# Transformer trunk: gated attention mixer and convolutional gated feed-forward layers

A Trainium2 kernel in Tile, and a series of changes to it. Each change is traced through the code, then its result is given.

Each layer normalises the activations `X` into split high and low parts `H`, runs an attention mixer with gates, and then a feed-forward part with a short convolution and a GELU gate. `product` and `seven` use three TensorE matmuls over high and low parts for each pair, and the blocks `up(j)` for `j` from 2 use seven half products on the sums in `S` instead of eight. The work is written as Python generators: `drive` runs a main generator beside a side one at a fixed ratio, and `chain` takes the next unit's preparing steps forward at each `"turn"`. Weights pass through rotating tiles of tags `wr`, `wh`, `wl`, `ql` and `ot`, results through PSUM banks of tags `ps`, `s`, `t` and `o`. Semaphores come from tracked reads and writes of each tile, and a tile that finds no free slot waits until an earlier tile of its tag has been read for the last time.

## The inputs

The reference program's inputs, by name, type and shape:

~~~text
x: float32 [1, 1024, 1024]
norm1: float32 [2, 1024]
w_in: float32 [2, 1024, 5120]
b_gate: float32 [2, 2048]
w_br: float32 [2, 512, 1024]
w_o: float32 [2, 1024, 1024]
norm2: float32 [2, 1024]
w_up: float32 [2, 1024, 5632]
conv_w: float32 [2, 3, 2816]
conv_b: float32 [2, 2816]
w_down: float32 [2, 2816, 1024]
norm_f: float32 [1024]
~~~

## The kernel

This version passes the check below. Parts that the changes do not touch are left out, as marked.

~~~python
import concourse.bass as bass
import concourse.tile as tile
from concourse import mybir
from concourse._compat import with_exitstack
from concourse.masks import make_identity
F32 = mybir.dt.float32
F32R = mybir.dt.float32r
I32 = mybir.dt.int32
BF16 = mybir.dt.bfloat16
AF = mybir.ActivationFunctionType
ALU = mybir.AluOpType
PSUM = bass.MemoryType.PSUM
DRAM = bass.MemoryType.DRAM
P = 128
T = 1024
D = 1024
KD = D // P
HF = 512
DFF = 2816
NF = DFF // P
W_A = 768
OFF_QA, OFF_KA, OFF_VA = 0, W_A, 2 * W_A
OFF_QB, OFF_KB, OFF_VB = 2304, 2560, 2816
OFF_G = 3072
SCALE = 0.125
FAR = 1e30
SLOPES = [2.0 ** (-8.0 * h / 12) for h in range(1, 13)]
EPS = 1e-6
GRP = 2
NRAW = 2
PT = 5
WARM = 6
RATE = (0.7, 0.85, 1.0, 0.9)
AHEAD = 200
def f32(ap):
    return ap.bitcast(F32)
@with_exitstack
def trunk_kernel(ctx, tc, x, norm1, w_in, b_gate, w_br, w_o, norm2, w_up, conv_w, conv_b, w_down, norm_f, out, depth=None, probe=None):
    nc = tc.nc
    act, dve, pe, pool = nc.scalar, nc.vector, nc.tensor, nc.gpsimd
    depth = depth or norm1.shape[0]
    xin, yout = x[0], out[0]
    cp = ctx.enter_context(tc.tile_pool(name="cp", bufs=1))
    sb = ctx.enter_context(tc.tile_pool(name="sb", bufs=1))
    ps = ctx.enter_context(tc.tile_pool(name="ps", bufs=2, space=PSUM))
    dr = ctx.enter_context(tc.tile_pool(name="dr", bufs=1, space=DRAM))
    ident = cp.tile([P, P], F32, name="ident")
    make_identity(nc, ident)
    ones = cp.tile([P, 1], F32, name="ones")
    pool.memset(ones, 1.0)
    eps = cp.tile([P, 1], F32, name="eps")
    pool.memset(eps, EPS)
    zero = cp.tile([P, 1], F32, name="zero")
    pool.memset(zero, 0.0)
    mask_b = cp.tile([P, P], BF16, name="mask_b")
    base0 = cp.tile([P, 256], BF16, name="base0")
    base2 = cp.tile([P, 256], BF16, name="base2")
    def masks():
        t = [sb.tile([P, 256], F32, tag="pt", bufs=PT, name=f"msk{i}") for i in range(3)]
# ... lines 60 to 66 left out
        rem = sb.tile([P, 256], I32, tag="pt", bufs=PT, name="rem")
# ... lines 68 to 72 left out
    g1 = cp.tile([P, 1, KD], F32, name="g1")
    g2 = cp.tile([P, 1, KD], F32, name="g2")
    bg = cp.tile([P, 1, 16], F32, name="bg")
    cw = cp.tile([P, 3, NF], F32, name="cw")
    cb = cp.tile([P, 1, NF], F32, name="cb")
    def columns(dst, src, raw):
        rows = src.shape[0] * (src.shape[1] // P)
        nc.sync.dma_start(raw[:rows, :], src.rearrange("a (c p) -> (a c) p", p=P))
        yield
        pt = ps.tile([P, 512], F32, tag="t", name="pt_c")
        pe.transpose(pt[:, :rows], raw[:rows, :], ident[:rows, :rows])
        dve.tensor_copy(dst.rearrange("p a c -> p (a c)"), pt[:, :rows])
    xs = [dr.tile([P, KD, HF], F32, name=f"xs{n}") for n in range(2)]
    gs = dr.tile([KD, 2, P, 2, HF], F32, name="gs")
    dn = [dr.tile([4, T], F32, name=f"dn{i}") for i in range(2)]
    df = [dr.tile([4, T], F32, name=f"df{i}") for i in range(2)]
    def bank(tag, name):
        return ps.tile([P, 512], F32, tag=tag, name=name)
    def small(name, dtype=F32):
        return sb.tile([P, 512], dtype, tag="pt", bufs=PT, name=name)
    def big(name, dtype=F32):
        return sb.tile([P, 2, T], dtype, tag="e8", bufs=6, name=name)
    def split(hi, lo, src):
        act.copy(hi, src)
        dve.tensor_tensor(lo, src, f32(hi), ALU.subtract)
    def weights(src, cols):
        per = 512 // cols
        got = []
        src = src.rearrange("(k p) n -> p k n", p=P)
        for r in range(0, KD, per):
            raw = sb.tile([P, per, cols], F32, tag="wr", bufs=NRAW, name="w_raw")
            nc.sync.dma_start(raw, src[:, r : r + per, :])
            hi = sb.tile([P, per, cols], F32R, tag="wh", bufs=4, name="w_hi")
            lo = sb.tile([P, per, cols], F32R, tag="wl", bufs=4, name="w_lo")
            split(hi, lo, raw)
            got += [(hi[:, i, :], lo[:, i, :]) for i in range(per)]
        return got
    def product(o, pairs, first=True, last=True):
        n = len(pairs)
        quantum = 2 * 512 // o.shape[-1]
        for i, ((lh, ll), (rh, rl)) in enumerate(pairs):
            pe.matmul(o, lh, rh, start=(first and i == 0), stop=False)
            pe.matmul(o, lh, rl, start=False, stop=False)
            pe.matmul(o, ll, rh, start=False, stop=(last and i == n - 1))
            if i % quantum == quantum - 1 and i < n - 1:
                yield
    def drive(side, main, ratio, lead=0):
        due = 0.0
        for _ in range(lead):
            next(main, 0)
        for _ in side:
            due += ratio
            while due >= 1.0:
                due -= 1.0
                if next(main, 0) == 0:
                    due = -1e9
        for _ in main:
            pass
    def relay(*units, primed=False):
        if not primed:
            next(units[0])
        for i, u in enumerate(units):
            if i + 1 < len(units):
                next(units[i + 1])
            yield from u
    class Dense:
        def __init__(self):
            self.main, self.fill, self.done = [], [], set()
            self.now = self.nxt = None
            self.due = 0.0
        def choose(self):
            if self.main and self.main[0][1] <= self.done:
                name, _, gen = self.main.pop(0)
            elif self.fill:
                name, gen = None, self.fill.pop(0)
            else:
                return None
            next(gen)
            return name, gen
        def step(self):
            while True:
                if self.now is None:
                    self.now = self.nxt or self.choose()
                    if self.now is None:
                        return False
                    self.nxt = self.choose()
                if next(self.now[1], 0) != 0:
                    return True
                self.done.add(self.now[0])
                self.now = None
        def advance(self, rate):
            self.due += rate
            while self.due >= 1.0:
                self.due -= 1.0
                if not self.step():
                    self.due = 0.0
        def until(self, names):
            while not set(names) <= self.done:
                assert self.step(), (names, self.done)
        def finish(self):
            while self.step():
                pass
# ... lines 175 to 194 left out
            def late(f=micro[-1][1], name=name):
                f()
                dense.done.add(name)
            nxt, nmicro = [], None
            pending = items[i + 1] if i + 1 < len(items) else None
            def begin():
                nonlocal pending, nxt, nmicro
                if pending and set(pending[1]) <= dense.done:
                    nxt, nmicro = pending[4]()
                    pending = None
# ... lines 205 to 230 left out
    H = [[None, None], [None, None]]
    def h_part(n, k):
        return H[n][0][:, k, :], H[n][1][:, k, :]
    def new_h(n):
        H[n] = [
            sb.tile([P, KD, HF], F32R, tag=f"hh{n}", name=f"hh{n}"),
            sb.tile([P, KD, HF], F32R, tag=f"hl{n}", name=f"hl{n}"),
        ]
    X = [None, None]
    def new_x(n):
        X[n] = sb.tile([P, KD, HF], F32, tag=f"x{n}", name=f"x{n}")
    ACC = [None, None]
    def norm_add(n, e):
        if e == 0:
            ACC[n] = sb.tile([P, 2, HF], F32, tag="ql", bufs=2, name="nrm")
        acc, sq = ACC[n][:, 0, :], ACC[n][:, 1, :]
        act.activation(sq if e else acc, X[n][:, e, :], AF.Square)
        if e:
            (dve if e % 3 == 2 else pool).tensor_tensor(acc, acc, sq, ALU.add)
    def norm(n, gain):
        acc = ACC[n][:, 0, :]
        ss = sb.tile([P, 8], F32, tag="ss", bufs=2, name="ss")
        yield
        tot = bank("t", "nrm_t")
        for c in range(4):
            pe.matmul(tot[:, c : c + 1], acc[:, c * P : (c + 1) * P], ones, start=True, stop=True, skip_group_check=True)
        yield
        act.activation(ss[:, 0:4], tot[:, 0:4], AF.Sqrt, bias=eps[:, 0:1], scale=1.0 / D)
        dve.reciprocal(ss[:, 4:8], ss[:, 0:4])
        yield
        rb = bank("t", "nrm_b")
        for c in range(4):
            pe.matmul(rb[:, c * P : (c + 1) * P], ss[:, 4 + c : 5 + c].to_broadcast([P, P]), ident, start=True, stop=True, skip_group_check=True)
        yield
        new_h(n)
        for e in range(KD):
            hf = small("hf")
            dve.scalar_tensor_tensor(hf, X[n][:, e, :], gain[:, e : e + 1], rb, ALU.mult, ALU.mult)
            hi, lo = H[n][0][:, e, :], H[n][1][:, e, :]
            act.copy(hi, hf)
            (pool if e % 2 else dve).tensor_tensor(lo, hf, f32(hi), ALU.subtract)
            if e < KD - 1:
                yield
    R = {}
    def values(key, l, off, tag, tiled):
        w = weights(w_in[l][:, off : off + 256], 256)
        yield
        vt = R[key] = sb.tile([P, 8, 4, P], F32R, tag=tag, name="v_" + tag)
        for m in range(4):
            o = bank("ps", "v_ps")
            for j in range(2):
                t = 2 * m + j
                n, c = t // 4, t % 4
                tok = slice(c, HF, 4) if tiled else slice(c * P, (c + 1) * P)
                pairs = []
                for k in range(KD):
                    hh, hl = h_part(n, k)
                    pairs.append(((hh[:, tok], hl[:, tok]), w[k]))
                yield from product(o[:, j * 256 : (j + 1) * 256], pairs)
                if j == 0:
                    yield
            ov = o.rearrange("p (j h c) -> p j h c", j=2, h=4)
            vv = vt[:, 2 * m : 2 * m + 2, :, :]
            act.copy(vv[:, :, :, 0:64], ov)
            dve.tensor_tensor(vv[:, :, :, 64:128], ov, f32(vv[:, :, :, 0:64]), ALU.subtract)
            yield
    def view(t, tiled, n):
        if tiled:
            return t.rearrange("p (r n j) -> p n r j", r=4, n=2)[:, n, :, :]
        return t[:, n * HF : (n + 1) * HF]
    def grid(o, tiled):
        return o.rearrange("p (j r) -> p r j", r=4) if tiled else o
    def keys_half(kt, w, n, tiled):
        o = bank("ps", "k_ps")
        yield from product(o, [(w[k], h_part(n, k)) for k in range(KD)])
        og = grid(o, tiled)
        ka, kb = view(kt[:, 0, :], tiled, n), view(kt[:, 1, :], tiled, n)
        act.copy(ka[0:64], og[0:64])
        act.copy(kb[64:128], og[64:128])
        dve.tensor_tensor(ka[64:128], og[0:64], f32(ka[0:64]), ALU.subtract)
        dve.tensor_tensor(kb[0:64], og[64:128], f32(kb[64:128]), ALU.subtract)
        yield
    def queries_half(q, w, n, tiled, scale):
        qt, ql = q
        o = bank("ps", "q_ps")
        yield from product(o, [(w[k], h_part(n, k)) for k in range(KD)])
        og = grid(o, tiled)
        qa, qb, qv = (view(a, tiled, n) for a in (qt[:, 0, :], qt[:, 1, :], ql))
        for q2, src in ((qa, og[0:64]), (qb, og[64:128])):
            act.mul(q2[0:64], src, scale)
            act.mul(q2[64:128], src, scale)
        dve.scalar_tensor_tensor(qv[0:64], og[0:64], scale, f32(qa[0:64]), ALU.mult, ALU.subtract)
        dve.scalar_tensor_tensor(qv[64:128], og[64:128], scale, f32(qb[64:128]), ALU.mult, ALU.subtract)
        yield
    def keys(key, l, off, tiled):
        w = weights(w_in[l][:, off : off + P], P)
        yield
        kt = R[key] = big("kt", F32R)
        for n in range(2):
            yield from keys_half(kt, w, n, tiled)
    def queries(key, l, off, tiled, scale):
        w = weights(w_in[l][:, off : off + P], P)
        yield
        q = R[key] = (big("qt", F32R), sb.tile([P, T], F32R, tag="ql", bufs=2, name="ql"))
        for n in range(2):
            yield from queries_half(q, w, n, tiled, scale)
    def keys_queries(kk, kq, l, offk, offq, scale):
        wk = weights(w_in[l][:, offk : offk + P], P)
        wq = weights(w_in[l][:, offq : offq + P], P)
        yield
        kt = R[kk] = big("kt", F32R)
        q = R[kq] = (big("qt", F32R), sb.tile([P, T], F32R, tag="ql", bufs=2, name="ql"))
        for n in range(2):
            yield from keys_half(kt, wk, n, False)
            yield from queries_half(q, wq, n, False, scale)
    def scores(o, s, q, k, qs, ks):
        qt, ql = q
        r = slice(64 * s, 64 * s + 64)
        pe.matmul(o, qt[:, s, qs], k[:, s, ks], start=True, stop=False, skip_group_check=True)
        pe.matmul(o, ql[r, qs], k[r, s, ks], start=False, stop=True, skip_group_check=True)
    def parts(src, n, name):
        hi, lo = small(name + "h", F32R), small(name + "l", F32R)
        with tc.high_priority(offset=AHEAD):
            split(hi[:, :n], lo[:, :n], src[:, :n])
        return hi, lo
    def fold(dst, o):
        n = o.shape[-1]
        tmp = small("fold")
        with tc.high_priority(offset=AHEAD):
            act.copy(tmp[0:64, :n], o[64:128, :])
            dve.tensor_tensor(dst, o[0:64, :], tmp[0:64, :n], ALU.add)
    def stick_item(pr, s, qp):
        if "ob" not in R:
            R["ob"] = big("ob")
        q, k, vt, ob = R["qb", pr], R["kb", pr], R["vb"], R["ob"]
        hd = 2 * pr + s
        rows, st, shared = {}, {}, {}
        def score(a):
            i = 2 * qp + a
            L = P * (i + 1)
            bt = rows[a] = sb.tile([P, T], F32, tag="p4", bufs=4, name="beta")
# ... lines 372 to 385 left out
        def blocks(kb):
            return [(j, a) for j in range(2) for a in range(2) if kb + j <= 2 * qp + a]
        def turn(kb):
            tp = bank("t", "sb_t")
            todo = blocks(kb)
            for c, (j, a) in enumerate(todo):
                pe.transpose(tp[:, c * P : c * P + P], rows[a][:, (kb + j) * P : (kb + j + 1) * P], ident)
            shared[kb] = parts(tp, len(todo) * P, "sb")
# ... lines 394 to 413 left out
    def near_item(pr, s):
        if s == 0:
            R["st0", pr] = sb.tile([P, 2, 2, 8], F32, tag="st0", bufs=2, name="st0")
# ... lines 417 to 421 left out
        def score(m):
            if m == 0:
                shared["bias"] = sb.tile([P, 512], F32, tag="bias", name="bias0")
                dve.tensor_scalar(shared["bias"][:, 0:256], base0, SLOPES[slot], None, ALU.mult)
            if m % 2 == 0:
                got[m // 2] = sb.tile([P, T], F32, tag="p4", bufs=4, name="p0")
# ... lines 428 to 435 left out
            for b, c, zz in todo:
# ... lines 437 to 439 left out
                act.activation(pp, pp, AF.Exp, bias=nm, scale=-1.0, accum_out=st[:, 1, s, b : b + 1])
        def turn(i, some):
            tp = bank("t", "t0")
            w = 0
            for kb, bs in some:
                for b in bs:
                    col = 256 * (b % 4) + (P if b == kb else 0)
                    pe.transpose(tp[:, w * P : (w + 1) * P], got[b // 4][:, col : col + P], ident)
                    w += 1
            shared[i] = parts(tp, w * P, "p0")
        def apply(i, some, n, first, last):
# ... lines 451 to 466 left out
            if last:
                fold(on[64 * s : 64 * s + 64, pr, n * HF : (n + 1) * HF], o)
                if s == 1 and n == 1:
                    tp = bank("t", "st0_t")
                    pe.transpose(tp[0:32, 0:P], st.rearrange("p a s b -> p (a s b)"), ident)
                    row = sb.tile([32, P], F32, tag="pt", bufs=PT, name="st0_r")
# ... lines 473 to 489 left out
    def tok_view(d):
        return d.rearrange("c (n j r) -> j c n r", n=2, r=4)
    def far_item(pr, s, r, share):
        slot = 2 * pr + s
        qk = [(R["q1", pr], R["k1", pr]), (R["q2", pr], R["k2", pr])]
        if s == 0 and r == 0:
            R["st1", pr] = sb.tile([P, 2, 2, 2, 4], F32, tag="st1", bufs=2, name="st1")
# ... lines 497 to 499 left out
        def score():
            if r == 0:
                bias = share["bias"] = sb.tile([P, 2, 256], F32, tag="bias", name="bias1")
# ... lines 503 to 505 left out
            pt = shared["p"] = sb.tile([P, T], F32, tag="p4", bufs=4, name="p1")
# ... lines 507 to 511 left out
            for n in range(2):
# ... lines 513 to 519 left out
                act.activation(flat, flat, AF.Exp, bias=nm, scale=-1.0, accum_out=st[:, 1, s, n, r : r + 1])
        def turn(g):
            pt = shared["p"]
            tp = bank("t", "t1")
            pe.transpose(tp[:, 0:P], pt[:, P * g : P * g + P], ident)
            pe.transpose(tp[:, P : 2 * P], pt[:, 256 + 256 * g : 384 + 256 * g], ident)
            pe.transpose(tp[:, 2 * P : 3 * P], pt[:, 384 + 256 * g : 512 + 256 * g], ident)
            shared[g] = parts(tp, 384, "p1")
        def apply(g):
# ... lines 529 to 535 left out
            if r % 2 == 1 and g == 1:
                if R["ot", pr] is None:
                    R["ot", pr] = sb.tile([P, T], F32, tag="ot", name="ot")
# ... lines 539 to 542 left out
    def join(pr):
        st, on, ot = R["st1", pr], R["on"], R["ot", pr]
        sn = sb.tile([P, 2, 2, 2, 4], F32, tag="sn", bufs=1, name="sn")
        nc.sync.dma_start(sn.rearrange("j a s n r -> j (a s) n r"), tok_view(dn[pr]))
        nat, far_ = (t.rearrange("j a s n r -> j a (s n r)") for t in (sn, st))
        w = sb.tile([P, 6, 16], F32, tag="sw", bufs=1, name="sw")
        f = sb.tile([P, 2, 16], F32, tag="sf", bufs=1, name="sf")
# ... lines 550 to 560 left out
        fn = sb.tile([P, T], F32, tag="p4", bufs=4, name="fn")
        ft = sb.tile([P, T], F32, tag="p4", bufs=4, name="ft")
# ... lines 563 to 571 left out
    def gate(l, c):
        ab, e = c % 2, c // 2
        cc = ab * KD + e
        w = weights(w_in[l][:, OFF_G + cc * P : OFF_G + (cc + 1) * P], P)
        yield
        for n in range(2):
            o = bank("ps", "g_ps")
            yield from product(o, [(w[k], h_part(n, k)) for k in range(KD)])
            t = small("gt")
            act.activation(t, o, AF.Identity, bias=bg[:, 0, cc : cc + 1])
            nc.sync.dma_start(gs[e, n, :, ab, :], t)
            yield
    def wo_chunk(l, n, e):
        w = weights(w_o[l][:, e * P : (e + 1) * P], P)
        yield
        o = bank("ps", "o_ps")
        yield from product(o, [(w[k], h_part(n, k)) for k in range(KD)])
        dve.tensor_tensor(X[n][:, e, :], X[n][:, e, :], o, ALU.add)
        norm_add(n, e)
        yield
    def residual_in():
        for n in range(2):
            for c in range(4):
                xr = sb.tile([P, T], F32, tag="ql", bufs=2, name="xr")
                t0 = n * HF + c * P
                nc.sync.dma_start(xr, xin[t0 : t0 + P, :])
                for e0 in (0, 4):
                    yield
                    tp = bank("ps", "x_t")
                    for e in range(4):
                        pe.transpose(tp[:, e * P : (e + 1) * P], xr[:, (e0 + e) * P : (e0 + e + 1) * P], ident)
                    act.copy(X[n][:, e0 : e0 + 4, c * P : (c + 1) * P], tp.rearrange("p (e t) -> p e t", e=4))
    def mixer(l, pending):
        R.clear()
        if l == 0:
            masks()
        vectors = setup(l)
        next(vectors)
        if l == 0:
            head = relay(values("vb", l, OFF_VB, "x0", False), keys_queries(("kb", 0), ("qb", 0), l, OFF_KB, OFF_QB, SCALE))
        else:
            head = relay(keys_queries(("kb", 0), ("qb", 0), l, OFF_KB, OFF_QB, SCALE), values("vb", l, OFF_VB, "x0", False))
        drive(pending, head, 2.0 if l == 0 else 0.7, 0 if l == 0 else 4)
        for _ in vectors:
            pass
        dense = Dense()
        dense.fill = [gate(l, c) for c in range(16)]
        def kq(name, pr, after, off, tiled, scale):
            offk, offq = (OFF_KB, OFF_QB) if name == "b" else (OFF_KA, OFF_QA)
            return [
                (None, after, keys(("k" + name, pr), l, offk + off, tiled)),
                (name + str(pr), after, queries(("q" + name, pr), l, offq + off, tiled, scale)),
            ]
        dense.main = [
            *kq("b", 1, set(), P, False, SCALE),
            ("v0", set(), values("v0", l, OFF_VA, "x1", False)),
            *kq("0", 0, {"B07s"}, 0, False, -SCALE),
            *kq("0", 1, {"B17s"}, P, False, -SCALE),
            ("v1", {"B17"}, values("v1", l, OFF_VA + 256, "x0", True)),
            *kq("1", 0, {"N01s"}, 256, True, -SCALE),
            *kq("2", 0, {"N11s"}, 512, True, -SCALE),
            ("v2", {"N11"}, values("v2", l, OFF_VA + 512, "x1", True)),
            *kq("1", 1, {"T07s"}, 256 + P, True, -SCALE),
            *kq("2", 1, {"T07s"}, 512 + P, True, -SCALE),
# ... lines 636 to 667 left out
        def gate_in(i):
            if i < len(todo):
                n, e = todo[i]
                gt = gts[i] = sb.tile([P, 2, HF], F32, tag="p4", bufs=4, name="gin")
                nc.sync.dma_start(gt, gs[e, n])
                act.activation(gt, gt, AF.Sigmoid)
        def branch_in(i):
            if i < len(todo):
                e, wb = todo[i][1], big("br_w", F32R)
                for q in range(2):
                    raw = sb.tile([P, 2, 256], F32, tag="wr", bufs=NRAW, name="br_raw")
                    nc.sync.dma_start(raw, w_br[l].rearrange("(k p) n -> p k n", p=P)[:, 2 * q : 2 * q + 2, e * P : (e + 2) * P])
                    split(*(wb[:, h, 512 * q : 512 * q + 512].rearrange("p (k n) -> p k n", k=2) for h in range(2)), raw)
                wbs.append([[wb[:, h, 512 * q : 512 * q + 512].rearrange("p (k n) -> p k n", k=2) for h in range(2)] for q in range(2)])
        def merged(n, e, m):
            split(H[n][0][:, e, :], H[n][1][:, e, :], m)
# ... lines 684 to 690 left out
        for i, (n, e) in enumerate(todo):
# ... lines 692 to 694 left out
            if e % 2 == 0:
                wb = wbs.pop(0)
                branch_in(i + 2)
            gt = gts.pop(i)
            ec = slice((e % 2) * P, (e % 2 + 1) * P)
            for ab, nm in enumerate("ab"):
                o = bank("st"[ab], "br_ps")
                (wh, wl), (xh, xl) = wb[ab], oh[nm]
                for _ in product(o, [((wh[:, c, ec], wl[:, c, ec]), (xh[:, c, sl], xl[:, c, sl])) for c in range(2)]):
                    pass
                with tc.high_priority(offset=AHEAD):
                    dve.tensor_tensor(gt[:, ab, :], gt[:, ab, :], o, ALU.mult)
            m = small("mrg")
            pool.tensor_tensor(m, gt[:, 0, :], gt[:, 1, :], ALU.add)
            late.append((n, e, m))
            if len(late) > 1:
                merged(*late.pop(0))
            gate_in(i + 3)
            next(residual, None)
        merged(*late.pop(0))
        for _ in residual:
            pass
        drive(norm(0, g2[:, 0, :]), relay(*wo, primed=True), 2.5, 36)
        return norm(1, g2[:, 0, :])
    def ffn(l, pending, final):
        G, W, S = {}, {}, {}
        def conv(j, n, o, halo):
            tap = [cw[:, i, j : j + 1] for i in range(3)]
            c = small("cv")
            act.activation(c, o, AF.Identity, bias=cb[:, 0, j : j + 1], scale=tap[2])
            dve.scalar_tensor_tensor(c[:, 1:], o[:, 0 : HF - 1], tap[1], c[:, 1:], ALU.mult, ALU.add)
            dve.scalar_tensor_tensor(c[:, 2:], o[:, 0 : HF - 2], tap[0], c[:, 2:], ALU.mult, ALU.add)
            if n == 0:
                dve.tensor_copy(halo, o[:, HF - 2 : HF])
            else:
                dve.scalar_tensor_tensor(c[:, 0:1], halo[:, 1:2], tap[1], c[:, 0:1], ALU.mult, ALU.add)
                dve.scalar_tensor_tensor(c[:, 0:2], halo, tap[0], c[:, 0:2], ALU.mult, ALU.add)
            act.activation(c, c, AF.Gelu)
            return c
        def gated(j, n, c, v):
            dve.tensor_tensor(c, c, v, ALU.mult)
            sl = slice(n * HF, (n + 1) * HF)
            split(G[j][0][:, sl], G[j][1][:, sl], c)
        def begin(j):
            if j < NF - 2:
                G[j] = [sb.tile([P, T], F32R, tag="p4", bufs=4, name="g") for _ in range(2)]
            else:
                both = big("g", F32R)
                G[j] = [both[:, i, :] for i in range(2)]
        def chain(units):
            for _ in range(3):
                next(units[0])
            for i, u in enumerate(units):
                then = units[i + 1] if i + 1 < len(units) else iter(())
                next(then, None)
                for word in u:
                    if word == "turn":
                        next(then, None)
                    else:
                        yield
        def part(j, vv, n, w, cs, halo):
            o = bank("s" if vv else "ps", "u_ps")
            yield from product(o, [(w[k], h_part(n, k)) for k in range(KD)])
            if vv == 0:
                cs[n] = conv(j, n, o, halo)
            else:
                gated(j, n, cs[n], o)
            yield
        def up_weights(j, vv):
            return weights(w_up[l][:, vv * DFF + j * P : vv * DFF + (j + 1) * P], P)
        def up_plain(j, order, turns, extra):
            yield
            yield
            w = [up_weights(j, 0), up_weights(j, 1)]
            yield
            begin(j)
            halo, cs = sb.tile([P, 2], F32, tag="halo", bufs=2, name="halo"), {}
            for i, (vv, n) in enumerate(order):
                also = extra.get(i, iter(()))
                for _ in part(j, vv, n, w[vv], cs, halo):
                    next(also, None)
                    yield
                for _ in also:
                    pass
                if i in turns:
                    yield "turn"
        def half(n, k):
            return [(H[n][0][:, 4 * k + i, :], H[n][1][:, 4 * k + i, :]) for i in range(4)]
        def sums_1():
            for t in (3, 1, 2):
                hi, lo = big("t_hi", F32R), big("t_lo", F32R)
                S[t] = [tuple(x.rearrange("p a (b c) -> p (a b) c", c=HF)[:, i, :] for x in (hi, lo)) for i in range(4)]
            for i in range(4):
                if i % 2 == 0:
                    b11s = sb.tile([P, 2, HF], F32, tag="ot", name="t_11")
                b12, t3 = bank("t", "t_12"), bank("o", "t_3")
                b22, b11 = sb.tile([P, HF], F32, tag="bias", name="t_22"), b11s[:, i % 2, :]
                pool.tensor_tensor(b22, *(f32(x) for x in half(1, 1)[i]), ALU.add)
                pool.tensor_tensor(b11, *(f32(x) for x in half(0, 0)[i]), ALU.add)
                dve.tensor_tensor(b12, *(f32(x) for x in half(1, 0)[i]), ALU.add)
                dve.tensor_tensor(t3, b22, b12, ALU.subtract)
                split(*S[3][i], t3)
                yield
                dve.tensor_tensor(b12, b12, b11, ALU.subtract)
                split(*S[1][i], b12)
                yield
                dve.tensor_tensor(b11, t3, b11, ALU.add)
                split(*S[2][i], b11)
                yield
        def sums_2():
            S[4] = half(1, 0)
            for i in range(4):
                t = sb.tile([P, HF], F32, tag="bias", name="t_21")
                pool.tensor_tensor(t, *(f32(x) for x in half(0, 1)[i]), ALU.add)
                for x in S[2][i]:
                    dve.tensor_tensor(t, t, f32(x), ALU.subtract)
                split(*S[4][i], t)
                yield
        def piece(src):
            hi = sb.tile([P, 512], F32R, tag="wh", bufs=4, name="w_hi")
            lo = sb.tile([P, 512], F32R, tag="wl", bufs=4, name="w_lo")
            split(hi, lo, src)
            return hi, lo
        def seven(o, w, b, first, last):
            for i, (rh, rl) in enumerate(b):
                c = slice(i * P, (i + 1) * P)
                pe.matmul(o, w[0][:, c], rh, start=(first and i == 0), stop=False, skip_group_check=True)
                pe.matmul(o, w[0][:, c], rl, start=False, stop=False, skip_group_check=True)
                pe.matmul(o, w[1][:, c], rh, start=False, stop=(last and i == 3), skip_group_check=True)
                if i == 1:
                    yield
        def up(j):
            def src(vv):
                return w_up[l][:, vv * DFF + j * P : vv * DFF + (j + 1) * P].rearrange("(k p) n -> p k n", p=P)
            ra = sb.tile([P, 2, 512], F32, tag="ql", bufs=2, name="up_a")
            nc.sync.dma_start(ra.rearrange("p a (k n) -> p (a k) n", n=P), src(0))
            rv = []
            for h in range(2):
                rv.append(sb.tile([P, 512], F32, tag="wr", bufs=NRAW, name="up_v"))
                nc.sync.dma_start(rv[h].rearrange("p (k n) -> p k n", n=P), src(1)[:, 4 * h : 4 * h + 4, :])
            a11, a12, a21, a22 = ra[:, 0, :], ra[:, 1, :], rv[0], rv[1]
            yield
            s3 = sb.tile([P, 512], F32, tag="bias", name="up_s")
            pool.tensor_tensor(s3, a11, a21, ALU.subtract)
            pool.tensor_tensor(a21, a21, a22, ALU.add)
            yield
            w1 = piece(a11)
            pool.tensor_tensor(a11, a21, a11, ALU.subtract)
            w6 = piece(a11)
            yield
            begin(j)
            halo = sb.tile([P, 2], F32, tag="halo", bufs=2, name="halo")
            c11, b1 = bank("ps", "u_c11"), bank("s", "u_p6")
            yield from seven(c11, w1, half(0, 0), True, True)
            u2 = small("u2")
            act.copy(u2, c11)
            w5 = piece(a21)
            yield
            yield from seven(b1, w6, S[2], True, True)
            dve.tensor_tensor(u2, u2, b1, ALU.add)
            w7 = piece(s3)
            yield "turn"
            yield
            b2, b3 = bank("ps", "u_c12"), bank("s", "u_c21")
            yield from seven(b2, w5, S[1], True, True)
            w2 = piece(a12)
            yield
            yield from seven(b3, w7, S[3], True, True)
            c22 = small("c22")
            dve.tensor_tensor(c22, u2, b3, ALU.add)
            dve.tensor_tensor(c22, c22, b2, ALU.add)
            pool.tensor_tensor(a12, a12, a11, ALU.subtract)
            w3 = piece(a12)
            yield
            yield from seven(c11, w2, half(0, 1), False, True)
            ca = conv(j, 0, c11, halo)
            w4 = piece(a22)
            yield "turn"
            yield
            yield from seven(b2, w3, half(1, 1), False, True)
            c12 = small("c12")
            dve.tensor_tensor(c12, u2, b2, ALU.add)
            cc = conv(j, 1, c12, halo)
            yield
            yield from seven(b3, w4, S[4], False, True)
            dve.tensor_tensor(u2, u2, b3, ALU.add)
            gated(j, 0, ca, u2)
            gated(j, 1, cc, c22)
            yield
        def down(js, n, e, sub=slice(0, HF)):
            ec = slice((e % 4) * P, (e % 4 + 1) * P)
            sl = slice(n * HF + sub.start, n * HF + sub.stop)
            o = bank("t" if e % 2 else "o", "d_ps")[:, : sub.stop - sub.start]
            pairs = []
            for j in js:
                wh, wl = W[j][e // 4]
                pairs.append(((wh[:, ec], wl[:, ec]), (G[j][0][:, sl], G[j][1][:, sl])))
            for _ in product(o, pairs):
                pass
            dve.tensor_tensor(X[n][:, e, sub], X[n][:, e, sub], o, ALU.add)
        def down_weights(js):
            def load(c):
                raw = sb.tile([P, 2, 512], F32, tag="ot", name="wd_raw")
                nc.sync.dma_start(raw, w_down[l][js[0] * P : (js[0] + 2) * P, c * 512 : (c + 1) * 512].rearrange("(j p) n -> p j n", p=P))
                return raw
            def pieces(raw, c):
                for i, j in enumerate(js):
                    W.setdefault(j, {})[c] = piece(raw[:, i, :])
            yield
            raw = load(0)
            yield
            pieces(raw, 0)
            yield
            pieces(load(1), 1)
        def last_weights(js):
            yield
            yield
            for j in js:
                both = big("wd", F32R)
                for c in range(2):
                    raw = sb.tile([P, 512], F32, tag="wr", bufs=NRAW, name="wd_raw")
                    nc.sync.dma_start(raw, w_down[l][j * P : (j + 1) * P, c * 512 : (c + 1) * 512])
                    W.setdefault(j, {})[c] = [both[:, i, c * 512 : (c + 1) * 512] for i in range(2)]
                    split(*W[j][c], raw)
            yield
        def down_all(js, halves=(0, 1)):
            yield from down_weights(js)
            yield "turn"
            yield "turn"
            for c in range(2):
                for n in halves:
                    for e in range(4 * c, 4 * c + 4):
                        down(js, n, e)
                        yield
        units = [
            up_plain(0, [(0, 0), (1, 0), (0, 1), (1, 1)], (0, 1), {}),
            up_plain(1, [(0, 0), (0, 1), (1, 1), (1, 0)], (1, 2), {0: (one := sums_1()), 1: one, 3: sums_2()}),
            down_all([0, 1], (1, 0)),
        ]
        for j in range(2, NF):
            units.append(up(j))
            if j % 2 == 0 and 2 < j < NF - 2:
                units.append(down_all([j - 2, j - 1]))
        last = [NF - 2, NF - 1]
        units += [down_all([NF - 4, NF - 3]), last_weights(last)]
        drive(pending, chain(units), 0.7, 2)
        return final(down, last)
    def enter(l):
        def go(down, js):
            for e in range(KD):
                down(js, 0, e)
                norm_add(0, e)
            nc.sync.dma_start(xs[0], X[0])
            def second():
                for e in range(KD):
                    down(js, 1, e)
                    norm_add(1, e)
                    yield
            drive(norm(0, g1[:, 0, :]), second(), 0.7, 2)
            nc.sync.dma_start(xs[1], X[1])
            return norm(1, g1[:, 0, :])
        return go
    def leave(down, js):
        gf = sb.tile([P, D], F32, tag="ot", name="gf")
        nc.sync.dma_start(gf, norm_f.partition_broadcast(P))
        def quarter(u):
            for e in range(KD):
                down(js, u // 2, e, slice(256 * (u % 2), 256 * (u % 2) + 256))
                yield
        def store(u):
            for c in range(2):
                n, t0 = u // 2, 256 * (u % 2) + c * P
                ss = sb.tile([P, 8], F32, tag="ss", bufs=2, name="ss")
                y = sb.tile([P, 2, HF], F32, tag="ql", bufs=2, name="y")
                tps = []
                for d2 in range(2):
                    tp = bank("s" if c else "ps", "y_t")
                    for d in range(4):
                        pe.transpose(tp[:, d * P : (d + 1) * P], X[n][:, 4 * d2 + d, t0 : t0 + P], ident)
                    act.activation(y[:, d2, :], tp, AF.Square, accum_out=ss[:, d2 : d2 + 1])
                    tps.append(tp)
                    yield
                dve.tensor_tensor(ss[:, 2:3], ss[:, 0:1], ss[:, 1:2], ALU.add)
                act.activation(ss[:, 3:4], ss[:, 2:3], AF.Sqrt, bias=eps[:, 0:1], scale=1.0 / D)
                dve.reciprocal(ss[:, 4:5], ss[:, 3:4])
                for d2 in range(2):
                    dve.scalar_tensor_tensor(y[:, d2, :], tps[d2], ss[:, 4:5], gf[:, d2 * HF : (d2 + 1) * HF], ALU.mult, ALU.mult)
                nc.sync.dma_start(yout[n * HF + t0 : n * HF + t0 + P, :], y.rearrange("p a b -> p (a b)"))
        for _ in quarter(0):
            pass
        for u in range(1, 4):
            g = quarter(u)
            next(g)
            next(g)
            drive(store(u - 1), g, 1.0)
        for _ in store(3):
            pass
    def first():
        gb = sb.tile([P, T], F32, tag="ot", name="gb")
        warm = sb.tile([P, 8], F32, tag="ss", bufs=2, name="warm")
# ... lines 995 to 998 left out
        for n in range(2):
            new_h(n)
            for c in range(4):
                t0 = n * HF + c * P
                xr = sb.tile([P, T], F32, tag="p4", bufs=4, name="xr")
# ... lines 1004 to 1006 left out
                sq = sb.tile([P, T], F32, tag="ql", bufs=2, name="xsq")
                ss = sb.tile([P, 8], F32, tag="ss", bufs=2, name="ss")
# ... lines 1009 to 1040 left out
_INS = ["x", "norm1", "w_in", "b_gate", "w_br", "w_o", "norm2", "w_up", "conv_w", "conv_b", "w_down", "norm_f"]
def kernel(**inputs):
# ... lines 1043 to 1047 left out
    for name in _INS:
        a = np.ascontiguousarray(inputs[name])
        arrays[f"in_{name}_dram"] = a
        args.append(nc.dram_tensor(f"in_{name}_dram", a.shape, mybir.dt.from_np(a.dtype), kind="ExternalInput").ap())
    args.append(nc.dram_tensor("out_0_dram", (1, T, D), F32, kind="ExternalOutput").ap())
# ... lines 1053 to 1057 left out
~~~

## The check

Each version is built for the chip and then run in the instruction-level simulator with its race detector on. The run must end, and the outputs must be finite and agree with the reference within bounds. A version can fail by a data race (a PSUM bank conflict among them), a semaphore race, a deadlock, NaN or inf, wrong values, a read of memory that it has not written, or a refusal by the build. The simulator fills memory that was never written with NaN and refuses most reads of bytes that still belong to an earlier tile. Tile gives a tile its slot at its first write; tiles of one tag take their slots in the order in which the code first writes them, while other ready work may be reordered; a deadlock over slots is found when the kernel is built.

## Change 1, to the kernel above

~~~diff
--- before.py
+++ after.py
@@ -246,7 +246,7 @@
         acc, sq = ACC[n][:, 0, :], ACC[n][:, 1, :]
         act.activation(sq if e else acc, X[n][:, e, :], AF.Square)
         if e:
-            (dve if e % 3 == 2 else pool).tensor_tensor(acc, acc, sq, ALU.add)
+            pool.tensor_tensor(acc, acc, sq, ALU.add)
     def norm(n, gain):
         acc = ACC[n][:, 0, :]
         ss = sb.tile([P, 8], F32, tag="ss", bufs=2, name="ss")
@@ -611,7 +611,7 @@
             head = relay(values("vb", l, OFF_VB, "x0", False), keys_queries(("kb", 0), ("qb", 0), l, OFF_KB, OFF_QB, SCALE))
         else:
             head = relay(keys_queries(("kb", 0), ("qb", 0), l, OFF_KB, OFF_QB, SCALE), values("vb", l, OFF_VB, "x0", False))
-        drive(pending, head, 2.0 if l == 0 else 0.7, 0 if l == 0 else 4)
+        drive(pending, head, 2.0 if l == 0 else 0.7, 0 if l == 0 else 2)
         for _ in vectors:
             pass
         dense = Dense()
~~~

The change gives every running sum in `norm_add` to `pool` and lowers the lead of `head` over `pending` in `mixer` from 4 to 2 for layers after the first. Two things are to be checked: whether each `pool` add into `acc` reads `sq` before the next `AF.Square` overwrites it, and whether every column of `H[1]` is written by `norm` before `head` reads it.

Seven adds per `n` follow the first square, for `e` from 1 to 7; those at `e` 2 and 5 move from `dve` to `pool`. ScalarE writes `sq`, the add reads it, and the next `AF.Square` writes the same half of `ACC[n]`: a tracked write after a read, so a wait stands between them. The Trainium skill's GPSIMD page has core k serve partitions 16k to 16k+15, and each add reads and writes `acc` in the same partitions. The sums hold on `pool`.

`norm` yields eleven times: four before `new_h(n)`, then once after each of columns 0 to 6. A half in `keys_queries` takes four yields, so steps 1 to 8 of `head` read only `H[0]`, and step 9 first reads `H[1]`, columns 0 and 1. With lead 2 and ratio 0.7, step 9 falls on the tenth or eleventh yield, when columns 0 to 5 are written. Steps 10 to 12 run after `norm` has ended, so each column is written before its read.

Verdict: it passes the check.

Result: the version passed the check.

## Change 2, to the kernel above

~~~diff
--- before.py
+++ after.py
@@ -776,10 +776,10 @@
                     yield
                 for _ in also:
                     pass
-                if i in turns:
-                    yield "turn"
         def half(n, k):
             return [(H[n][0][:, 4 * k + i, :], H[n][1][:, 4 * k + i, :]) for i in range(4)]
+        def whole(dst, parts_):
+            pool.tensor_tensor(dst, f32(parts_[0]), f32(parts_[1]), ALU.add)
         def sums_1():
             for t in (3, 1, 2):
                 hi, lo = big("t_hi", F32R), big("t_lo", F32R)
~~~

The change removes the `yield "turn"` that `up_plain` gave after chosen parts, and adds a helper `whole` that nothing calls. Two things are to be checked: whether `chain` still runs every preparing step of `up_plain(1)` and `down_all` before its results are read, and whether the new order of first writes in tags `wh`, `wl` and `ot` lets every tile get a slot.

`chain` gives each following unit one `next` before it runs the current one. For `up_plain(1)` that spends its first bare `yield`; the second one and the weights then run inside `for word in u`, as words that are not `"turn"`, ahead of `begin(j)`. The first `down_all` likewise spends its first `yield`, then runs `load(0)`, `pieces(raw, 0)` and `pieces(load(1), 1)` itself before the first `down` reads `W`. Every preparing step still runs before its result is read.

`up_plain(0)` fills the four slots of `wh` and of `wl`. The four tiles of `up_plain(1)` now follow all four parts of unit 0, and the four pieces of `down_all` follow all parts of unit 1, so each slot's last reader is written earlier. `w1` and `w6` of `up(2)` wait for the `c` = 0 pieces, which the first eight of sixteen `down` calls read, and no matmul of `up(2)` stands before those. In `ot`, two `t_11` tiles and then two `wd_raw` tiles pass through one slot, each split before the next is written.

Verdict: it passes the check.

Result: the version passed the check.

## Change 3, to the kernel above

~~~diff
--- before.py
+++ after.py
@@ -894,7 +894,10 @@
             dve.tensor_tensor(X[n][:, e, sub], X[n][:, e, sub], o, ALU.add)
         def down_weights(js):
             def load(c):
-                raw = sb.tile([P, 2, 512], F32, tag="ot", name="wd_raw")
+                if js[0] == 0:
+                    raw = sb.tile([P, 2, 512], F32, tag="ql", bufs=2, name="wd_raw")
+                else:
+                    raw = sb.tile([P, 2, 512], F32, tag="ot", name="wd_raw")
                 nc.sync.dma_start(raw, w_down[l][js[0] * P : (js[0] + 2) * P, c * 512 : (c + 1) * 512].rearrange("(j p) n -> p j n", p=P))
                 return raw
             def pieces(raw, c):
~~~

The change puts the `wd_raw` tiles of the first `down_weights` pair in tag `ql` with two buffers, and leaves those of later pairs in `ot`. Two things are to be checked: whether `wd_raw` and `up_a`, first written in code order, each find one of the two `ql` slots released, and whether `pieces` reads the same layout from either tag.

`load(0)` of pair [0, 1] runs at the first turn of `up_plain(1)` and `pieces(raw, 0)` at the second. Then `chain` takes `up(2)` to its first `yield`, which loads `up_a`, and `pieces(load(1), 1)` follows. The order in `ql` is `wd_raw`, `up_a`, `wd_raw`, and next the `up_a` of `up(3)`. The `nrm` tiles before them were last read by the `tot` matmuls of `norm`, so the first two requests take both slots.

The third needs the first `wd_raw` released, by two `piece` calls. Their `wh` tiles take slots of the `vv` = 0 weights, read in parts 0 and 1 of `up_plain(1)`. The fourth needs the other two `piece` calls, in slots of the `vv` = 1 weights, read in parts 2 and 3. None of those parts needs `ql`, so each request is served.

Either branch makes `[P, 2, 512]` in `F32`, 4096 bytes per partition, the same as `nrm` and `up_a`. `pieces` reads `raw[:, i, :]` of the tile that `load` returned, so the layout is the same under both tags.

Verdict: it passes the check.

Result: the version passed the check.

## Change 4, on top of change 1

~~~diff
--- before.py
+++ after.py
@@ -736,11 +736,7 @@
             sl = slice(n * HF, (n + 1) * HF)
             split(G[j][0][:, sl], G[j][1][:, sl], c)
         def begin(j):
-            if j < NF - 2:
-                G[j] = [sb.tile([P, T], F32R, tag="p4", bufs=4, name="g") for _ in range(2)]
-            else:
-                both = big("g", F32R)
-                G[j] = [both[:, i, :] for i in range(2)]
+            G[j] = [sb.tile([P, T], F32R, tag="p4", bufs=4, name="g") for _ in range(2)]
         def chain(units):
             for _ in range(3):
                 next(units[0])
@@ -798,7 +794,7 @@
                 dve.tensor_tensor(b12, b12, b11, ALU.subtract)
                 split(*S[1][i], b12)
                 yield
-                dve.tensor_tensor(b11, t3, b11, ALU.add)
+                dve.tensor_tensor(b11, b22, b11, ALU.add)
                 split(*S[2][i], b11)
                 yield
         def sums_2():
@@ -906,17 +902,6 @@
             pieces(raw, 0)
             yield
             pieces(load(1), 1)
-        def last_weights(js):
-            yield
-            yield
-            for j in js:
-                both = big("wd", F32R)
-                for c in range(2):
-                    raw = sb.tile([P, 512], F32, tag="wr", bufs=NRAW, name="wd_raw")
-                    nc.sync.dma_start(raw, w_down[l][j * P : (j + 1) * P, c * 512 : (c + 1) * 512])
-                    W.setdefault(j, {})[c] = [both[:, i, c * 512 : (c + 1) * 512] for i in range(2)]
-                    split(*W[j][c], raw)
-            yield
         def down_all(js, halves=(0, 1)):
             yield from down_weights(js)
             yield "turn"
@@ -933,10 +918,10 @@
         ]
         for j in range(2, NF):
             units.append(up(j))
-            if j % 2 == 0 and 2 < j < NF - 2:
+            if j % 2 == 0 and j > 2:
                 units.append(down_all([j - 2, j - 1]))
         last = [NF - 2, NF - 1]
-        units += [down_all([NF - 4, NF - 3]), last_weights(last)]
+        units.append(down_weights(last))
         drive(pending, chain(units), 0.7, 2)
         return final(down, last)
     def enter(l):
~~~

The change keeps every `G` in `p4`, replaces `last_weights` by `down_weights(last)`, moves the last `down_all` to just after `up(NF - 2)`, and forms `S[2]` from `b22` instead of `t3`. Two things are to be checked: whether the last `G` tiles get `p4` slots once the earlier pair's `down` calls have read theirs, and whether `b22 + b11` is the sum that `seven` needs in `S[2]`.

Each `G[j]` takes two of the four `p4` slots. `G[20]` is first written by `gated` at the end of `up(20)`, while `G[18]` and `G[19]` hold all four. The unit that follows is `down_all([18, 19])`, whose sixteen `down` calls read those tiles and their own pieces and need no `G[20]`; they free the slots for `G[20]` and then `G[21]`. That place holds.

Write s for `a21` + `a22`. `up` forms `c22` as `a11`·`b11` + (s − `a11`)·`S[2]` + (`a11` − `a21`)·(`b22` − `b12`) + s·(`b12` − `b11`), and needs `a21`·`b12` + `a22`·`b22`. With `S[2]` = `b22` − `b12` + `b11` all other terms cancel. `t3` is `b22` − `b12`, so `t3` + `b11` was that sum. The new line, `dve.tensor_tensor(b11, b22, b11, ALU.add)`, leaves out − `b12`, and (s − `a11`)·`b12` stays in `c22`.

`c12` takes the same error through `u2`, and the last `u2` keeps (`a21` − `a11`)·`b12`; only `c11` is right. This repeats for `j` from 2 to 21, so the outputs are wrong.

Verdict: it gives wrong values.

Result: the version gave wrong values.

~~~text
output 0 (1, 1024, 1024): relative error 8.579e-01 (under 2e-2 is asked for); farthest at (0, 551, 167): -2.292698621749878 for 2.5419509410858154
~~~

## Change 5, on top of change 1

~~~diff
--- before.py
+++ after.py
@@ -736,11 +736,7 @@
             sl = slice(n * HF, (n + 1) * HF)
             split(G[j][0][:, sl], G[j][1][:, sl], c)
         def begin(j):
-            if j < NF - 2:
-                G[j] = [sb.tile([P, T], F32R, tag="p4", bufs=4, name="g") for _ in range(2)]
-            else:
-                both = big("g", F32R)
-                G[j] = [both[:, i, :] for i in range(2)]
+            G[j] = [sb.tile([P, T], F32R, tag="p4", bufs=4, name="g") for _ in range(2)]
         def chain(units):
             for _ in range(3):
                 next(units[0])
@@ -767,6 +763,8 @@
             yield
             w = [up_weights(j, 0), up_weights(j, 1)]
             yield
+            yield "turn"
+            yield "turn"
             begin(j)
             halo, cs = sb.tile([P, 2], F32, tag="halo", bufs=2, name="halo"), {}
             for i, (vv, n) in enumerate(order):
@@ -906,17 +904,6 @@
             pieces(raw, 0)
             yield
             pieces(load(1), 1)
-        def last_weights(js):
-            yield
-            yield
-            for j in js:
-                both = big("wd", F32R)
-                for c in range(2):
-                    raw = sb.tile([P, 512], F32, tag="wr", bufs=NRAW, name="wd_raw")
-                    nc.sync.dma_start(raw, w_down[l][j * P : (j + 1) * P, c * 512 : (c + 1) * 512])
-                    W.setdefault(j, {})[c] = [both[:, i, c * 512 : (c + 1) * 512] for i in range(2)]
-                    split(*W[j][c], raw)
-            yield
         def down_all(js, halves=(0, 1)):
             yield from down_weights(js)
             yield "turn"
@@ -933,10 +920,10 @@
         ]
         for j in range(2, NF):
             units.append(up(j))
-            if j % 2 == 0 and 2 < j < NF - 2:
+            if j % 2 == 0 and j > 2:
                 units.append(down_all([j - 2, j - 1]))
         last = [NF - 2, NF - 1]
-        units += [down_all([NF - 4, NF - 3]), last_weights(last)]
+        units.append(down_weights(last))
         drive(pending, chain(units), 0.7, 2)
         return final(down, last)
     def enter(l):
~~~

The change keeps every `G` in `p4`, replaces `last_weights` by `down_weights(last)`, moves the last `down_all` to just after `up(NF - 2)`, and makes `up_plain` yield two turns before `begin(j)`. Two things are to be checked: whether the weights of `up_plain(1)`, now written before the matmuls of `up_plain(0)`, can wait for `wh` and `wl` slots, and whether the last `G` tiles find `p4` slots released.

Three nexts bring `up_plain(0)` past its weights, four tiles in `wh` and four in `wl`. `up_plain(1)` gets one `next` and the two new turns, so its own four and four are written before the first matmul of unit 0 and must wait. What waits are copies and subtractions on ScalarE and VectorE; unit 0's matmuls need only unit 0's weights, `H` and banks, its `conv` and `gated` use `pt`, `halo` and `p4`, and `norm` uses `pt`, `ss`, `t` and the tiles of `new_h`, so that work may pass them. No matmul of `up_plain(1)` stands ahead, and the four parts release all slots. The turns after parts 0 and 1 draw `"turn"` words from `up_plain(1)`, which `next(then, None)` drops, so no step is lost.

In `p4`, `G[18]` and `G[19]` hold four slots when `up(20)` writes `G[20]`. `down_all([18, 19])` comes next and reads them in sixteen `down` calls, which need no `G[20]`; two slots go to it and two to `G[21]`. `down_weights(last)` gets one `next` and two turns, then runs `pieces(load(1), 1)` itself, so `W` is complete before `final`.

Verdict: it passes the check.

Result: the version passed the check.

## Change 6, on top of change 5

~~~diff
--- before.py
+++ after.py
@@ -736,7 +736,11 @@
             sl = slice(n * HF, (n + 1) * HF)
             split(G[j][0][:, sl], G[j][1][:, sl], c)
         def begin(j):
-            G[j] = [sb.tile([P, T], F32R, tag="p4", bufs=4, name="g") for _ in range(2)]
+            if j < NF - 2:
+                G[j] = [sb.tile([P, T], F32R, tag="p4", bufs=4, name="g") for _ in range(2)]
+            else:
+                both = big("g", F32R)
+                G[j] = [both[:, i, :] for i in range(2)]
         def chain(units):
             for _ in range(3):
                 next(units[0])
@@ -758,7 +762,7 @@
             yield
         def up_weights(j, vv):
             return weights(w_up[l][:, vv * DFF + j * P : vv * DFF + (j + 1) * P], P)
-        def up_plain(j, order, turns, extra):
+        def up_plain(j, order, extra):
             yield
             yield
             w = [up_weights(j, 0), up_weights(j, 1)]
@@ -774,39 +778,39 @@
                     yield
                 for _ in also:
                     pass
-                if i in turns:
-                    yield "turn"
         def half(n, k):
             return [(H[n][0][:, 4 * k + i, :], H[n][1][:, 4 * k + i, :]) for i in range(4)]
+        def whole(dst, parts_):
+            pool.tensor_tensor(dst, f32(parts_[0]), f32(parts_[1]), ALU.add)
         def sums_1():
             for t in (3, 1, 2):
                 hi, lo = big("t_hi", F32R), big("t_lo", F32R)
                 S[t] = [tuple(x.rearrange("p a (b c) -> p (a b) c", c=HF)[:, i, :] for x in (hi, lo)) for i in range(4)]
             for i in range(4):
-                if i % 2 == 0:
-                    b11s = sb.tile([P, 2, HF], F32, tag="ot", name="t_11")
-                b12, t3 = bank("t", "t_12"), bank("o", "t_3")
-                b22, b11 = sb.tile([P, HF], F32, tag="bias", name="t_22"), b11s[:, i % 2, :]
-                pool.tensor_tensor(b22, *(f32(x) for x in half(1, 1)[i]), ALU.add)
-                pool.tensor_tensor(b11, *(f32(x) for x in half(0, 0)[i]), ALU.add)
-                dve.tensor_tensor(b12, *(f32(x) for x in half(1, 0)[i]), ALU.add)
-                dve.tensor_tensor(t3, b22, b12, ALU.subtract)
-                split(*S[3][i], t3)
+                p = sb.tile([P, 2, HF], F32, tag="ql", bufs=2, name="t_p")
+                q = sb.tile([P, 2, HF], F32, tag="ql", bufs=2, name="t_q")
+                b11, b12, b22 = p[:, 0, :], p[:, 1, :], q[:, 0, :]
+                whole(b22, half(1, 1)[i])
+                whole(b12, half(1, 0)[i])
+                dve.tensor_tensor(b22, b22, b12, ALU.subtract)
+                split(*S[3][i], b22)
                 yield
+                whole(b11, half(0, 0)[i])
                 dve.tensor_tensor(b12, b12, b11, ALU.subtract)
                 split(*S[1][i], b12)
                 yield
-                dve.tensor_tensor(b11, t3, b11, ALU.add)
+                dve.tensor_tensor(b11, b22, b11, ALU.add)
                 split(*S[2][i], b11)
                 yield
         def sums_2():
             S[4] = half(1, 0)
             for i in range(4):
-                t = sb.tile([P, HF], F32, tag="bias", name="t_21")
-                pool.tensor_tensor(t, *(f32(x) for x in half(0, 1)[i]), ALU.add)
-                for x in S[2][i]:
-                    dve.tensor_tensor(t, t, f32(x), ALU.subtract)
-                split(*S[4][i], t)
+                p = sb.tile([P, 2, HF], F32, tag="ql", bufs=2, name="t_p")
+                b21, t2 = p[:, 0, :], p[:, 1, :]
+                whole(b21, half(0, 1)[i])
+                whole(t2, S[2][i])
+                dve.tensor_tensor(b21, b21, t2, ALU.subtract)
+                split(*S[4][i], b21)
                 yield
         def piece(src):
             hi = sb.tile([P, 512], F32R, tag="wh", bufs=4, name="w_hi")
@@ -879,6 +883,14 @@
             gated(j, 0, ca, u2)
             gated(j, 1, cc, c22)
             yield
+        def wdown(j):
+            both = big("wd", F32R)
+            hi, lo = both[:, 0, :], both[:, 1, :]
+            for c in (slice(0, 512), slice(512, 1024)):
+                raw = sb.tile([P, 512], F32, tag="wr", bufs=NRAW, name="wd_raw")
+                nc.sync.dma_start(raw, w_down[l][j * P : (j + 1) * P, c])
+                split(hi[:, c], lo[:, c], raw)
+            W[j] = [[x[:, h * 512 : (h + 1) * 512] for x in (hi, lo)] for h in range(2)]
         def down(js, n, e, sub=slice(0, HF)):
             ec = slice((e % 4) * P, (e % 4 + 1) * P)
             sl = slice(n * HF + sub.start, n * HF + sub.stop)
@@ -890,41 +902,39 @@
             for _ in product(o, pairs):
                 pass
             dve.tensor_tensor(X[n][:, e, sub], X[n][:, e, sub], o, ALU.add)
-        def down_weights(js):
+        def down_all(js):
             def load(c):
-                raw = sb.tile([P, 2, 512], F32, tag="ot", name="wd_raw")
+                raw = R["wd"] = sb.tile([P, 2, 512], F32, tag="ot", name="wd_raw")
                 nc.sync.dma_start(raw, w_down[l][js[0] * P : (js[0] + 2) * P, c * 512 : (c + 1) * 512].rearrange("(j p) n -> p j n", p=P))
-                return raw
-            def pieces(raw, c):
+            def pieces(c):
                 for i, j in enumerate(js):
-                    W.setdefault(j, {})[c] = piece(raw[:, i, :])
-            yield
-            raw = load(0)
-            yield
-            pieces(raw, 0)
-            yield
-            pieces(load(1), 1)
-        def down_all(js, halves=(0, 1)):
-            yield from down_weights(js)
+                    W.setdefault(j, {})[c] = piece(R["wd"][:, i, :])
+            load(0)
+            yield
+            yield
+            pieces(0)
+            yield
+            load(1)
+            pieces(1)
             yield "turn"
             yield "turn"
             for c in range(2):
-                for n in halves:
+                for n in range(2):
                     for e in range(4 * c, 4 * c + 4):
                         down(js, n, e)
                         yield
         units = [
-            up_plain(0, [(0, 0), (1, 0), (0, 1), (1, 1)], (0, 1), {}),
-            up_plain(1, [(0, 0), (0, 1), (1, 1), (1, 0)], (1, 2), {0: (one := sums_1()), 1: one, 3: sums_2()}),
-            down_all([0, 1], (1, 0)),
+            up_plain(0, [(0, 0), (1, 0), (0, 1), (1, 1)], {}),
+            up_plain(1, [(0, 0), (0, 1), (1, 1), (1, 0)], {0: (one := sums_1()), 1: one, 3: sums_2()}),
         ]
         for j in range(2, NF):
             units.append(up(j))
-            if j % 2 == 0 and j > 2:
+            if j % 2 == 0 and j < NF - 2:
                 units.append(down_all([j - 2, j - 1]))
-        last = [NF - 2, NF - 1]
-        units.append(down_weights(last))
         drive(pending, chain(units), 0.7, 2)
+        last = list(range(NF - 4, NF))
+        for j in last:
+            wdown(j)
         return final(down, last)
     def enter(l):
         def go(down, js):
~~~

The change moves the temporaries of `sums_1` and `sums_2` to tag `ql`, reorders the units and turns, and loads the last four down weights through `wdown`. Two things are to be checked: whether `up_a`, `t_p` and `t_q` can all be served by the two `ql` slots in their written order, and whether the `wd` and `g` tiles fit `e8` once `S` is released.

When `up_plain(1)` becomes the current unit, `next(then, None)` runs `up(2)` to its first `yield`, and `up_a` takes one of two `ql` slots. In part 0, `sums_1` first writes `b22`, so `t_q` takes the other. `whole(b12, half(1, 0)[i])` then needs `t_p`, a third slot.

`t_q` is read by `dve.tensor_tensor(b22, b22, b12, ALU.subtract)`, which needs `b12` in `t_p`, so it stays. `up_a` stays until `w3 = piece(a12)`. In `wh` the order is `w1`, `w6`, `w5`, `w7`, `w2`, `w3` over four slots: `w2` takes the slot of `w1`, and `w3` waits for another. The next matmuls on TensorE are `seven(b1, w6, S[2], True, True)`; the kernel is traced under `tc.manual_schedule` for TensorE, which keeps its matmuls in the order written, so the readers of `w5`, `w7` and `w2` stand behind them. `S[2]` needs `t_p`, which closes the circle: `t_p`, `up_a`, `w3`, `w6`, `S[2]`, `t_p`.

In `e8`, two `g` and four `wd` tiles would fit the six slots that `S` gives back, but the build stops at `ql`.

Verdict: it deadlocks.

Result: the version deadlocked.

~~~text
DeadlockException: Deadlock detected!
Tile wd_raw_7492 (needed by I-7493, InstDMACopy from kernel.py::908) is waiting for a slot of tag 'ot' of pool 'sb' (bufs=1); all of that tag's slots are held by wd_raw_7336.
Tile t_p_7144 (needed by I-7147, InstTensorTensor from kernel.py::784) is waiting for a slot of tag 'ql' of pool 'sb' (bufs=2); all of that tag's slots are held by t_q_7145, up_a_7110.
Tile up_v_7490 (needed by I-7491, InstDMACopy from kernel.py::836) is waiting for a slot of tag 'wr' of pool 'sb' (bufs=2); all of that tag's slots are held by up_v_7114, up_v_7488.
Tile w_hi_7412 (needed by I-7414, InstTensorCopy from kernel.py::96) is waiting for a slot of tag 'wh' of pool 'sb' (bufs=4); all of that tag's slots are held by w_hi_7124, w_hi_7357, w_hi_7374, w_hi_7392.
[cut]
~~~

## Change 7, on top of change 3

~~~diff
--- before.py
+++ after.py
@@ -30,6 +30,7 @@
 NRAW = 2
 PT = 5
 WARM = 6
+TURNS = (2, 9)
 RATE = (0.7, 0.85, 1.0, 0.9)
 AHEAD = 200
 def f32(ap):
@@ -242,23 +243,29 @@
     ACC = [None, None]
     def norm_add(n, e):
         if e == 0:
-            ACC[n] = sb.tile([P, 2, HF], F32, tag="ql", bufs=2, name="nrm")
-        acc, sq = ACC[n][:, 0, :], ACC[n][:, 1, :]
-        act.activation(sq if e else acc, X[n][:, e, :], AF.Square)
+            ACC[n] = sb.tile([P, HF], F32, tag="ql", bufs=2, name="nrm")
+        acc = ACC[n]
+        sq = small("sq") if e else acc
+        act.activation(sq, X[n][:, e, :], AF.Square)
         if e:
-            (dve if e % 3 == 2 else pool).tensor_tensor(acc, acc, sq, ALU.add)
-    def norm(n, gain):
-        acc = ACC[n][:, 0, :]
+            (dve if e % 3 == 1 else pool).tensor_tensor(acc, acc, sq, ALU.add)
+    def table(func, after):
+        junk = sb.tile([P, 1], F32, tag="junk", name="junk")
+        act.activation(junk, after, func, bias=eps[:, 0:1], scale=0.0)
+    def norm(n, gain, tag, then=None):
+        acc = ACC[n]
         ss = sb.tile([P, 8], F32, tag="ss", bufs=2, name="ss")
         yield
-        tot = bank("t", "nrm_t")
+        tot = bank(tag, "nrm_t")
         for c in range(4):
             pe.matmul(tot[:, c : c + 1], acc[:, c * P : (c + 1) * P], ones, start=True, stop=True, skip_group_check=True)
         yield
         act.activation(ss[:, 0:4], tot[:, 0:4], AF.Sqrt, bias=eps[:, 0:1], scale=1.0 / D)
         dve.reciprocal(ss[:, 4:8], ss[:, 0:4])
-        yield
-        rb = bank("t", "nrm_b")
+        if then:
+            table(then, ss[:, 4:5])
+        yield
+        rb = bank(tag, "nrm_b")
         for c in range(4):
             pe.matmul(rb[:, c * P : (c + 1) * P], ss[:, 4 + c : 5 + c].to_broadcast([P, P]), ident, start=True, stop=True, skip_group_check=True)
         yield
@@ -611,7 +618,7 @@
             head = relay(values("vb", l, OFF_VB, "x0", False), keys_queries(("kb", 0), ("qb", 0), l, OFF_KB, OFF_QB, SCALE))
         else:
             head = relay(keys_queries(("kb", 0), ("qb", 0), l, OFF_KB, OFF_QB, SCALE), values("vb", l, OFF_VB, "x0", False))
-        drive(pending, head, 2.0 if l == 0 else 0.7, 0 if l == 0 else 4)
+        drive(pending, head, 2.0 if l == 0 else 0.7, 0 if l == 0 else 2)
         for _ in vectors:
             pass
         dense = Dense()
@@ -714,8 +721,9 @@
         merged(*late.pop(0))
         for _ in residual:
             pass
-        drive(norm(0, g2[:, 0, :]), relay(*wo, primed=True), 2.5, 36)
-        return norm(1, g2[:, 0, :])
+        table(AF.Sqrt, gt[:, 1, 0:1])
+        drive(norm(0, g2[:, 0, :], "t"), relay(*wo, primed=True), 2.5, 36)
+        return norm(1, g2[:, 0, :], "t", AF.Gelu)
     def ffn(l, pending, final):
         G, W, S = {}, {}, {}
         def conv(j, n, o, halo):
@@ -804,7 +812,9 @@
         def sums_2():
             S[4] = half(1, 0)
             for i in range(4):
-                t = sb.tile([P, HF], F32, tag="bias", name="t_21")
+                if i % 2 == 0:
+                    b21s = sb.tile([P, 2, HF], F32, tag="ot", name="t_21")
+                t = b21s[:, i % 2, :]
                 pool.tensor_tensor(t, *(f32(x) for x in half(0, 1)[i]), ALU.add)
                 for x in S[2][i]:
                     dve.tensor_tensor(t, t, f32(x), ALU.subtract)
@@ -839,7 +849,7 @@
             pool.tensor_tensor(a21, a21, a22, ALU.add)
             yield
             w1 = piece(a11)
-            pool.tensor_tensor(a11, a21, a11, ALU.subtract)
+            dve.tensor_tensor(a11, a21, a11, ALU.subtract)
             w6 = piece(a11)
             yield
             begin(j)
@@ -920,19 +930,20 @@
                     W.setdefault(j, {})[c] = [both[:, i, c * 512 : (c + 1) * 512] for i in range(2)]
                     split(*W[j][c], raw)
             yield
-        def down_all(js, halves=(0, 1)):
+        def down_all(js, halves=(0, 1), extra=iter(())):
             yield from down_weights(js)
-            yield "turn"
-            yield "turn"
-            for c in range(2):
-                for n in halves:
-                    for e in range(4 * c, 4 * c + 4):
-                        down(js, n, e)
-                        yield
+            todo = [(n, e) for c in range(2) for n in halves for e in range(4 * c, 4 * c + 4)]
+            for i, (n, e) in enumerate(todo):
+                if i in TURNS:
+                    yield "turn"
+                down(js, n, e)
+                if i % 2 == 1:
+                    next(extra, None)
+                yield
         units = [
             up_plain(0, [(0, 0), (1, 0), (0, 1), (1, 1)], (0, 1), {}),
-            up_plain(1, [(0, 0), (0, 1), (1, 1), (1, 0)], (1, 2), {0: (one := sums_1()), 1: one, 3: sums_2()}),
-            down_all([0, 1], (1, 0)),
+            up_plain(1, [(0, 0), (0, 1), (1, 1), (1, 0)], (1, 2), {0: (one := sums_1()), 1: one}),
+            down_all([0, 1], (1, 0), sums_2()),
         ]
         for j in range(2, NF):
             units.append(up(j))
@@ -941,6 +952,7 @@
         last = [NF - 2, NF - 1]
         units += [down_all([NF - 4, NF - 3]), last_weights(last)]
         drive(pending, chain(units), 0.7, 2)
+        table(AF.Sqrt, f32(G[last[1]][1][:, HF : HF + 1]))
         return final(down, last)
     def enter(l):
         def go(down, js):
@@ -953,9 +965,9 @@
                     down(js, 1, e)
                     norm_add(1, e)
                     yield
-            drive(norm(0, g1[:, 0, :]), second(), 0.7, 2)
+            drive(norm(0, g1[:, 0, :], "s"), second(), 0.7, 5)
             nc.sync.dma_start(xs[1], X[1])
-            return norm(1, g1[:, 0, :])
+            return norm(1, g1[:, 0, :], "s", AF.Sigmoid)
         return go
     def leave(down, js):
         gf = sb.tile([P, D], F32, tag="ot", name="gf")
~~~

The change puts the squares of `norm_add` after the first in `pt`, adds `table` activations, gives `norm` a bank tag, and runs `sums_2` inside the first `down_all` with `TURNS`. Two things are to be checked: whether `sums_2` overwrites `half(1, 0)` after its last old read and before `seven` reads `S[4]`, and whether the `pt` and `ot` tiles get slots in their written order.

`down_all([0, 1], (1, 0), sums_2())` calls `next(extra, None)` at each odd `i` of sixteen, and the calls at 1, 3, 5 and 7 each rewrite one column of `half(1, 0)`. The old columns are read by the `n` = 1 parts of both `up_plain` units and by `b12` in `sums_1`, all in earlier units. `TURNS` takes `up(2)` only through `s3`, `w1` and `w6`, with no matmul; `seven(b3, w4, S[4], False, True)` comes when `up(2)` itself runs. The overwrite lies between the two.

In `pt`, each `sq` is read by one add and each `hf` by one copy and one subtraction. Beside `second`, `hf` needs `X[0]` and `rb`, now in tag `s`, and `sq` needs `X[1]` after a `down` in `t` or `o`. Neither needs a later `pt` tile, so the five slots turn over.

In `ot` the order is `t_11` twice, `t_21` at `i` 1 and 5, then `wd_raw` of pair [2, 3]; the first pair's lie in `ql`. Each is split before the next is written, so one slot serves. `table` reads only written columns.

Verdict: it passes the check.

Result: the version passed the check.

## Change 8, on top of change 7

~~~diff
--- before.py
+++ after.py
@@ -129,6 +129,12 @@
                     due = -1e9
         for _ in main:
             pass
+    def abreast(*gens):
+        gens = list(gens)
+        while gens:
+            gens = [g for g in gens if next(g, 0) != 0]
+            if gens:
+                yield
     def relay(*units, primed=False):
         if not primed:
             next(units[0])
@@ -348,8 +354,7 @@
         kt = R[kk] = big("kt", F32R)
         q = R[kq] = (big("qt", F32R), sb.tile([P, T], F32R, tag="ql", bufs=2, name="ql"))
         for n in range(2):
-            yield from keys_half(kt, wk, n, False)
-            yield from queries_half(q, wq, n, False, scale)
+            yield from abreast(keys_half(kt, wk, n, False), queries_half(q, wq, n, False, scale))
     def scores(o, s, q, k, qs, ks):
         qt, ql = q
         r = slice(64 * s, 64 * s + 64)
@@ -777,9 +782,9 @@
             yield
             begin(j)
             halo, cs = sb.tile([P, 2], F32, tag="halo", bufs=2, name="halo"), {}
-            for i, (vv, n) in enumerate(order):
+            for i, parts_ in enumerate(order):
                 also = extra.get(i, iter(()))
-                for _ in part(j, vv, n, w[vv], cs, halo):
+                for _ in abreast(*(part(j, vv, n, w[vv], cs, halo) for vv, n in parts_)):
                     next(also, None)
                     yield
                 for _ in also:
@@ -941,8 +946,8 @@
                     next(extra, None)
                 yield
         units = [
-            up_plain(0, [(0, 0), (1, 0), (0, 1), (1, 1)], (0, 1), {}),
-            up_plain(1, [(0, 0), (0, 1), (1, 1), (1, 0)], (1, 2), {0: (one := sums_1()), 1: one}),
+            up_plain(0, [[(0, 0)], [(1, 0)], [(0, 1), (1, 1)]], (0, 1), {}),
+            up_plain(1, [[(0, 0)], [(0, 1)], [(1, 1)], [(1, 0)]], (1, 2), {0: (one := sums_1()), 1: one}),
             down_all([0, 1], (1, 0), sums_2()),
         ]
         for j in range(2, NF):
~~~

The change adds `abreast`, which interleaves `keys_half` with `queries_half` in `keys_queries`, and the last two parts of `up_plain(0)`. Two things are to be checked: whether `conv` has set `cs[1]` before `gated` of the interleaved part uses it, and whether `norm` in `pending` has written each column of `H[1]` before the `n = 1` matmuls in `keys_queries` read it.

In the third entry of `up_plain(0)`, `abreast` advances part (0, 1) and then part (1, 1) in each round. In round four the first runs `cs[n] = conv(j, n, o, halo)`, and after it the second runs `gated(j, n, cs[n], o)`. `cs[1]` is set before its use, so that place holds.

In `keys_queries` one yield now stands for a round of both halves. `n` = 0 takes four rounds instead of eight steps, and step 5 of `head` reads columns 0 and 1 of `H[1]`. `drive(pending, head, ...)` has lead 2 and ratio 0.7 for later layers: step 3 follows yield 2 of `norm`, step 4 yield 3, and step 5 yield 5. `norm` spends four yields before `new_h(n)`, and its fifth follows column 0 only.

Step 5 therefore reads column 1 of the new `hh1` before `act.copy(hi, hf)` has written it; those bytes still hold the `hh1` of the preceding feed-forward. Step 6 reads columns 2 and 3 after yield 6, when only 0 and 1 are written. The read is refused, and a chip would multiply old values.

Verdict: it reads memory that it has not written, or goes out of bounds.

Result: the version read memory that it had not written, or went out of bounds.

~~~text
RuntimeError: Attempt to read data for sbuf tensor hh1_12352 (id: 1609) accessed memory that's potentially conflicting with
  - hh1_6982 (line 243, id: 885)
~~~
